# A change to a kernel

A Trainium2 kernel in raw Bass. Each change is traced through the code before it is run; then its result is given, and at the end why.

## The inputs

From the reference program:

~~~python
D_MODEL = 1024
BATCH = 1
SEQ = 256
DEPTH = 2
HEAD_DIM = 64
N_TOK_HEADS = 12
N_KV_HEADS = 3
GQA_GROUP = N_TOK_HEADS // N_KV_HEADS
N_MEM_HEADS = 4
N_MEM = 256
Q_W = N_TOK_HEADS * HEAD_DIM
KV_W = N_KV_HEADS * HEAD_DIM
QM_W = N_MEM_HEADS * HEAD_DIM
IN_W = Q_W + 2 * KV_W + QM_W
MIX_WIDTH = Q_W + QM_W
D_FF = -(-8 * D_MODEL // (3 * 256)) * 256
N_MIXERS = 3
BLOCK = 128
A_RADIUS = 128
C_GROUPS = ((128, 1), (512, 4), (2048, 16))
ROPE_THETA = 500000.0
ROPE_DIMS = HEAD_DIM // 4
AXIAL_THETA = 10000.0
GRID_W = 64
EPS = 1e-6
N_A = (DEPTH + 2) // N_MIXERS
N_B = (DEPTH + 1) // N_MIXERS
ATTN_SCALE = HEAD_DIM ** -0.5
Q_BLOCK = 128
D_FF_2 = 2816
NEG_BIG = -1e30
FORCE_SCORE = 1e9
A_HEADS = 6
A_Q_RANK = 192
A_KV_RANK = 128
A_NOPE = 64
A_ROPE = 32
A_V = 64
B_HEADS = 6
B_KV_GROUPS = 2
B_HPG = B_HEADS // B_KV_GROUPS
B_DH = 64
B_ROT = B_DH // 4
CMP_LEN = 32
CMP_STRIDE = 16
SLC_LEN = 64
SLC_TOPN = 16
WINDOW = 512
C_HEADS = 4
C_DH = 32
C_ROT = C_DH // 4
def setup_inputs(seed=0):
    out = dict(first_inputs(seed))
    for name, value in second_inputs(seed + 1).items():
        if name != "x":
            out[name + "_2"] = value
    return out
def setup_inputs(seed=0):
    import zlib
    import numpy as np
    out = dict(_drawn_inputs(seed))
    spreads = {}
    factors = {'mem_norm_g': 4.317,
     'attn_sink': 8.0,
     'qk_norm_g': 8.0,
     'g_ffn_pre': 2.711,
     'g_ffn_post': 3.699,
     'ffn1_norm_2': 8.0,
     'mix_norm_2': 7.398,
     'mla_q_norm_2': 8.0,
     'mla_kv_norm_2': 8.0,
     'nsa_pe_k_2': 8.0,
     'nsa_pe_v_2': 6.298,
     'nsa_phi_k1_2': 4.716,
     'nsa_phi_k2_2': 4.316,
     'diff_lq1_2': 8.0,
     'diff_lk1_2': 8.0,
     'diff_lq2_2': 8.0,
     'diff_lk2_2': 8.0,
     'diff_sub_norm_2': 55.524,
     'ffn2_norm_2': 8.0,
     'final_norm_2': 8.262}
    for name, (base, spread) in spreads.items():
        noise = np.random.default_rng([zlib.crc32(name.encode()), seed]).standard_normal(out[name].shape)
        drawn = base * np.exp(spread * noise) if base else spread * noise
        out[name] = jnp.asarray(drawn.astype(out[name].dtype))
    for name, factor in factors.items():
        out[name] = (out[name] * factor).astype(out[name].dtype)
    return out
~~~

## The kernel

This version passes the check below. Parts that the changes do not touch are left out, as marked.

~~~python
from contextlib import ExitStack
import concourse.bass as bass
from concourse import mybir
import numpy as np
F32 = mybir.dt.float32
F32R = mybir.dt.float32r
BF16 = mybir.dt.bfloat16
I32 = mybir.dt.int32
ALU = mybir.AluOpType
ACT = mybir.ActivationFunctionType
AX = mybir.AxisListType
P = 128
SEQ = 256
NT = SEQ // P
D = 1024
KC = D // P
DFF = 2816
NG = DFF // 256
UW = 2048
RING = 3
# ... lines 21 to 38 left out
N_CMP, CMP_LEN, CMP_STRIDE = 15, 32, 16
# ... lines 40 to 42 left out
FULL, CAUSAL, BAND = "full", "causal", "band"
# ... lines 44 to 74 left out
        self.name, self.sem, self.noted, self.n = name, sem, noted, 0
    def mark(self, key=None, by=1):
        self.n += by
        self.noted[self.name, key] = self.n
        return by
    def at(self, key):
        return self.noted.get((self.name, key), 1)
class Unit:
    def __init__(self, q, k, first, end, value):
        self.q, self.k, self.first, self.end, self.value = q, k, first, end, value
# ... lines 85 to 127 left out
def second_part():
# ... lines 129 to 153 left out
    for i in range(B_H // 2):
        for j, (k, v) in enumerate(((19, B_VS), (21, B_VW))):
# ... lines 156 to 176 left out
def build(nc, a, noted):
    with ExitStack() as ctx:
# ... lines 179 to 186 left out
        w_hi = [sb(f"w_hi{s}", UW, F32R) for s in range(RING)]
        w_lo = [sb(f"w_lo{s}", UW, F32R) for s in range(RING)]
        x_at = sb("x", NT * D)
        h_at = sb("h", NT * D)
        xt = sb("xt", 2 * KC * SEQ, F32R)
        xt_end = room[0]
        gain = [sb(f"gain{s}", D) for s in range(2)]
        junk_at = room[0]
        junk = sb("junk", D)
# ... lines 196 to 213 left out
        osum = sb("osum", NT * D)
        phi1 = [sb(f"phi1_{w}", CMP_LEN * HD // 2, at=o_base + 4096 * i) for i, w in enumerate("kv")]
# ... lines 216 to 220 left out
        hid_hi = [sb(f"hid_hi{s}", 512, F32R, at=f_base + 2048 * s) for s in range(2)]
        hid_lo = [sb(f"hid_lo{s}", 512, F32R, at=f_base + 2048 * (2 + s)) for s in range(2)]
# ... lines 223 to 231 left out
        h_base = 16512 + 4 * (3 * RING * UW + NT * D)
# ... lines 233 to 239 left out
        hid_c, hid_e = (sb(n, 30, at=m_base + 1376 + 256 * i) for i, n in enumerate(("hid_c", "hid_e")))
# ... lines 241 to 243 left out
        diff_t, diff_r = (sb(n, SEQ, at=xt_end - 2048 * (KC - 3 - i) + 1024)
                          for i, n in enumerate(("diff_t", "diff_r")))
# ... lines 246 to 251 left out
        cmp_max, cmp_coef = (sb(n, 12, at=sink_at + 64 * (i + 1)) for i, n in enumerate(("cmp_max", "cmp_coef")))
        assert max(room[0], mem_end) <= 229368, room[0]
        pair = [ctx.enter_context(nc.psum_tensor(f"pair{i}", [P, 1024], F32)) for i in range(2)]
        bank = [pair[i // 2][:, 512 * (i % 2):512 * (i % 2 + 1)] for i in range(4)] + [
            ctx.enter_context(nc.psum_tensor(f"bank{i}", [P, 512], F32)) for i in range(4, 8)]
        G_B, U_B, ACC = pair[0], pair[1], bank[4:8]
# ... lines 258 to 274 left out
        def columns(w, first):
            return w[:, bass.ds(first, 256)].rearrange("(c p) n -> p c n", p=P)
        def rows(w, first):
            return w[bass.ds(first, 256), :].rearrange("(m p) n -> p m n", p=P)
        def plan_projection(w, parts):
            for first, _ in parts:
                units.append(columns(w, first))
# ... lines 282 to 288 left out
        def plan_ffn(wg, wu, wd, last=False):
            ffns.append((len(units), wg, wu, wd, last))
            units.extend([None] * (3 * NG))
        for l in range(2):
            plan_projection(a["w_mem_kv"][l], ((0, 256), (256, 256)))
            for first, n in GROUPS1:
                for r in range(2):
                    units.append(a["w_in"][l][512 * r:512 * (r + 1), first:first + n]
# ... lines 297 to 338 left out
        squares, head_squares, rstd_ready = sig("squares"), sig("head_squares"), sig("rstd_ready")
        rows_ready, turned, turned_hi, turned_lo = (
            sig(n) for n in ("rows_ready", "turned", "turned_hi", "turned_lo"))
        proj_out, prep_ready, small_act = sig("proj_out"), sig("prep_ready"), sig("small_act")
        heads_turned, heads_out_a, heads_out_v = (
            sig(n) for n in ("heads_turned", "heads_out_a", "heads_out_v"))
        blocks_ready, heads_normed = sig("blocks_ready"), sig("heads_normed")
# ... lines 346 to 362 left out
        def slot(i, first, last, lo=0, hi=SEQ):
            src, at = slot_home(i)
            return src[first:last, (i - at) * SEQ + lo:(i - at) * SEQ + hi]
# ... lines 366 to 371 left out
        def window_slots(w):
            src, first = slot_home(w.slot)
            at = (w.slot - first) * SEQ
            return src[0:w.rows, at:at + SEQ * len(w.sources)]
        def both(tile, t, kind):
            lo, w = scores_at(kind, t)
            return tile[:, :].rearrange("p (u s) -> p u s", u=2)[:, :, lo:lo + w]
# ... lines 379 to 396 left out
        def scores_at(kind, t):
            ix = [i for i, b in enumerate(BLOCKS[kind]) if b[0] == t]
# ... lines 399 to 429 left out
                        load(u + 6 + 3 * j, columns(wu, 512 * i + 256 * (j + 2)), i)
                        load(u + 7 + 3 * j, rows(wd, 512 * i + 256 * (j + 1)), i)
                load(u + 29, columns(wg, 256 * 10))
                load(u + 30, columns(wu, 256 * 10))
                load(u + 31, rows(wd, 256 * 9))
                load(u + 32, rows(wd, 256 * 10))
                u += 3 * NG
            for t in range(NT):
                sp.wait_ge(rows_ready.sem, rows_ready.at(("final", t)))
                sp.dma_start(a["out"][0, P * t:P * (t + 1), :], h[:, t, :]).then_inc(out_stored, 16)
            sp.wait_ge(out_stored, 16 * NT)
        @block.gpsimd
        def _(pool):
            def zero(view, key):
                pool.memset(view, 0.0).then_inc(pool_order.sem, pool_order.mark(key))
            def load_gain(j):
                if j >= 2:
                    pool.wait_ge(prep_ready.sem, prep_ready.at(GAIN_USED[j - 2]))
                pool.dma_start(gain[j % 2][:, :], gains[j].partition_broadcast(P))\
                    .then_inc(gain_landed[j % 2], 16)
            def power(scales, key, source=squares):
                pool.wait_ge(source.sem, source.at(key))
                for lo, hi, n in scales:
                    pool.tensor_scalar(sumsq[:, lo:hi], sumsq[:, lo:hi], 1.0 / n, EPS, ALU.mult,
                                       ALU.add).then_inc(pool_order.sem, pool_order.mark())
                pool.wait_ge(pool_order.sem, pool_order.n)
                lo, hi = scales[0][0], scales[-1][1]
                pool.tensor_tensor(rstd[:, lo:hi], sumsq[:, lo:hi], half[:, lo:hi], ALU.pow)\
                    .then_inc(rstd_ready.sem, rstd_ready.mark(key))
            pool.memset(half[:, :], -0.5).then_inc(pool_order.sem, pool_order.mark())
            pool.memset(ones[:, :], 1.0).then_inc(pool_order.sem, pool_order.mark("ones"))
            def blocks(l, w):
                pool.wait_ge(heads_out_a.sem, heads_out_a.at((l, True, ("kc 1", "vc 1")[w])))
                if w == 0:
                    pool.wait_ge(prep_ready.sem, prep_ready.at(("pe_t", l)))
                    pool.wait_ge(prep_ready.sem, prep_ready.at(("heads", l, "kw")))
                b4 = blk[w][:, :].rearrange("p (o g n) -> p g n o", o=16, g=B_G)
                for q in range(2):
                    rows_ = slice(HD * q, HD * (q + 1))
                    kc = kcv_t[:, SEQ * (2 * w + 1 - q):SEQ * (2 * w + 3 - q)].rearrange("p (g s) -> p g s", g=B_G)
                    for c in range(2):
                        seg = kc[rows_, :, 16 * c:16 * c + 240].rearrange("p g (n o l) -> p g n o l", o=8, l=2)
                        term = pe_t[rows_, 16 * w + 8 * c:16 * w + 8 * c + 8]
                        for g in range(B_G):
                            pool.tensor_tensor(
                                b4[rows_, g, :, 8 * c:8 * c + 8], seg[:, g, :, :, q],
                                term.unsqueeze(1).to_broadcast([HD, N_CMP, 8]), ALU.add)\
                                .then_inc(blocks_ready.sem, blocks_ready.mark((l, w)))
            def norm_heads():
                pool.wait_ge(rstd_ready.sem, rstd_ready.n)
                col, n, g, j_ = QK_PIECES["q 23"]
                tab = qk_table[:, :].rearrange("p (w t j s f) -> p w t j s f", w=2, t=NT, j=4, s=2)
                def steps(t):
                    qk = proj[:, t, col:col + HD * n].rearrange("p (h d) -> p h d", d=HD)
                    factor = head_factors(g, j_, t, n)
                    q4 = proj[:, t, col:col + HD * n].rearrange("p (h s f) -> p h s f", h=n, s=2)
                    x1, x2 = q4[:, :, :, 0:16], q4[:, :, :, 16:32]
                    c1, s1, c2, s2 = (tab[:, 0, t, j].unsqueeze(1).to_broadcast([P, n, 2, 16]) for j in range(4))
                    t1, t2 = (osum[:, o:o + 32 * n].rearrange("p (h s f) -> p h s f", h=n, s=2)
                              for o in (256 * t, 256 * t + 128))
                    return [(qk, qk, factor.to_broadcast([P, n, HD]), ALU.mult),
                            (t1, x1, s1, ALU.mult), (t2, x2, s2, ALU.mult), (x1, x1, c1, ALU.mult),
                            (x1, x1, t2, ALU.subtract), (x2, x2, c2, ALU.mult), (x2, x2, t1, ALU.add)]
                for i, pair in enumerate(zip(steps(0), steps(1))):
                    for out, in0, in1, op in pair:
                        if i:
                            pool.wait_ge(heads_normed.sem, heads_normed.n - 1)
                        pool.tensor_tensor(out, in0, in1, op).then_inc(heads_normed.sem, heads_normed.mark("q 23"))
            def norm(j, source=squares):
                c = norm_column(j)
                power([(c, c + 2, D)], ("norm", j), source)
            def norm_halves(j):
                c = norm_column(j)
                for t in range(NT):
                    power([(c + t, c + t + 1, D)], ("norm", j, t), head_squares)
            norm(0)
            pool.dma_start(qk_gain[:, :], a["qk_norm_g"][0].rearrange("a b -> (a b)").partition_broadcast(P))\
                .then_inc(tables_landed, 16)
            pool.dma_start(sink[:, :], a["attn_sink"][0].partition_broadcast(P)).then_inc(tables_landed, 16)
            pool.dma_start(posi[:, :], a["positions_2"][0].rearrange("(t p) -> p t", p=P),
                           allow_slow_non_contiguous=True)\
                .then_inc(tables_landed, 16)
            load_gain(0)
            load_gain(1)
            for l in range(2):
                norm(1 + 4 * l)
                if l == 1:
                    for g in range(2):
                        power([(32 + 16 * g, 48 + 16 * g, HD)], ("qk", g), head_squares)
                    norm_heads()
                norm_halves(2 + 4 * l)
                if l:
                    load_gain(3)
                norm(3 + 4 * l)
                norm_halves(4 + 4 * l)
                load_gain(2 + 2 * l)
            for l in range(2):
                norm(9 + 3 * l)
                if l:
                    pool.wait_ge(turned_lo.sem, turned_lo.at(("o2", 0, 7)))
# ... lines 530 to 544 left out
                for w, which in enumerate("kv"):
# ... lines 546 to 565 left out
        def _(act):
            def split_hi(u, i=0):
# ... lines 568 to 571 left out
                act.activation(w_hi[s][:, 0:filled(u)], raw[s][:, 0:filled(u)], ACT.Copy).then_inc(hi_ready, 1)
# ... lines 573 to 579 left out
                for p in range(4):
                    act.wait_ge(turned.sem, turned.at((name, p)))
                    if used and p == 0:
                        act.wait_ge(unit_used, used)
                    for e in range(2):
                        c = 2 * p + e
                        act.activation(hi_half(to, c), TURN[p][:, SEQ * e:SEQ * (e + 1)], ACT.Copy,
                                       scale=gain_t(j, c))\
                           .then_inc(turned_hi.sem, turned_hi.mark((name, p)))
            def projection(u0, parts, col0, k0, j, after=None, home=None):
                n = norm_column(j)
                factor = [rstd[:, n + t:n + t + 1] for t in range(NT)]
                for k, (first, new) in enumerate(parts):
                    if u0 + k + AHEAD < TOTAL:
                        split_hi(u0 + k + AHEAD)
                    act.wait_ge(unit_used, u0 + k + 1)
                    if k == 0:
                        act.wait_ge(rstd_ready.sem, rstd_ready.at(("norm", j)))
                    src = (home[k] if home else ACC[(k0 + k) % 4])[:, :].rearrange("p (t n) -> p t n", t=NT)
                    col = col0 + first + 256 - new
                    for t in range(NT):
                        act.activation(proj[:, t, col:col + new], src[:, t, 256 - new:], ACT.Copy,
                                       scale=factor[t])\
                           .then_inc(proj_out.sem, proj_out.mark(("unit", u0 + k)))
                    if after and k in after:
                        after[k]()
            def first_projection(u0, l):
                n = norm_column(1 + 4 * l)
                for k in range(6):
                    g = k // 2
                    first, width = GROUPS1[g]
                    split_hi(u0 + k + AHEAD)
                    if k % 2 == 0:
                        continue
                    if k == 5:
                        for name in ("q 45", "k 12", "k 01"):
                            copy_windows(part, l, name)
                    act.wait_ge(unit_used, u0 + k + 1)
                    if g == 0:
                        act.wait_ge(rstd_ready.sem, rstd_ready.at(("norm", 1 + 4 * l)))
                    for t in range(NT):
                        src = ACC[2 * (g % 2) + t][:, 0:width]
                        if l == 1 and g < 2:
                            o = 1024 * g + 512 * t
                            act.activation(osum[:, o:o + 512], src, ACT.Square, scale=rstd[:, n + t:n + t + 1])\
                               .then_inc(small_act.sem, small_act.mark(("qk squares", g)))
                    for t in range(NT):
                        act.activation(proj[:, t, first:first + width], ACC[2 * (g % 2) + t][:, 0:width], ACT.Copy,
                                       scale=rstd[:, n + t:n + t + 1])\
                           .then_inc(proj_out.sem, proj_out.mark(("unit", u0 + k)))
            def out_projection(u0, norm=False):
                def squares_out(t, b):
                    c = 16 + 2 * t + b
                    act.activation(junk[:, 0:512], out_bank(False, t, b), ACT.Square,
                                   accum_out=sumsq[:, c:c + 1])\
                       .then_inc(squares.sem, squares.mark(("piece", l, t, b)))
                    act.wait_ge(squares.sem, squares.n)
                for k in range(3):
                    split_hi(u0 + k + AHEAD)
                if norm:
                    act.wait_ge(unit_used, u0 + 3)
                    squares_out(0, 0)
                    squares_out(1, 0)
                    act.wait_ge(o_half, l + 1)
                    squares_out(0, 1)
                    act.wait_ge(unit_used, u0 + 4)
                    squares_out(1, 1)
                split_hi(u0 + 3 + AHEAD)
            def ffn(f):
                u0, _, _, _, last = ffns[f]
                base = NG * f
                def gate_cross_out(g, p):
                    act.wait_ge(unit_used, gate_done(u0, g))
                    act.activation(by_m(gate_sum[p]), cross_half(G_B), ACT.Copy).then_inc(gate_cross, 1)
                def group(g, p, first=False):
                    if not first:
                        gate_cross_out(g, p)
                    act.wait_ge(gates_ready, base + g + 1)
                    act.activation(act_g[p][:, :], hid[p][:, :], ACT.Silu).then_inc(silu_ready, 1)
                    act.wait_ge(unit_used, gate_done(u0, g) + 1)
                    act.activation(by_m(up_sum[p]), cross_half(U_B), ACT.Copy).then_inc(up_cross, 1)
                    act.wait_ge(hidden_ready, base + g + 1)
                    act.activation(hid_hi[p][:, :], hid[p][:, :], ACT.Copy).then_inc(hidden_hi, 1)
                split_hi(u0 + 2)
                gate_cross_out(0, 0)
                split_hi(u0 + 3)
                group(0, 0, True)
                split_hi(u0 + 4)
                split_hi(u0 + 5)
                group(1, 1)
                split_hi(u0 + 6)
                with act.Fori(0, 4) as i:
                    for j in range(2):
                        split_hi(u0 + 7 + 3 * j, i)
                        split_hi(u0 + 8 + 3 * j, i)
                        group(2 * i + j + 2, j)
                        split_hi(u0 + 9 + 3 * j, i)
                split_hi(u0 + 31)
                split_hi(u0 + 32)
                group(10, 0)
# ... lines 680 to 688 left out
            def attend(part, l, hooks={}):
# ... lines 690 to 693 left out
                def exps(n, u):
                    for t in range(NT):
                        lo, w = scores_at(part.pairs[n].kind, t)
                        c = 4 * n + 2 * u + t
                        act.activation(probs[n % 3][:, 512 * u + lo:512 * u + lo + w],
                                       S_B[n % 2][:, 512 * u + lo:512 * u + lo + w], ACT.Exp,
# ... lines 700 to 756 left out
            for l in range(2):
# ... lines 758 to 762 left out
                projection(u, ((0, 256), (256, 256)), W_IN1, 2, 0, {0: turn_x},
                           [ACC[2] if l == 0 else bank[3], ACC[3]])
# ... lines 765 to 775 left out
                for t in range(NT):
# ... lines 777 to 780 left out
                    for b in range(2):
                        c = 16 + 2 * t + b
                        act.activation(junk[:, 256:768], ACC[2 * t + b][:, :], ACT.Square,
# ... lines 784 to 790 left out
            for l in range(2):
# ... lines 792 to 797 left out
                def latent_squares():
                    act.wait_ge(proj_out.sem, proj_out.n)
                    for t in range(NT):
                        for o, (lo, hi) in ((12, (0, A_QR)), (14, (A_QR, A_QR + A_KVR))):
                            act.activation(junk[:, 512:512 + hi - lo], proj[:, t, lo:hi], ACT.Square,
# ... lines 803 to 816 left out
                def gates():
                    act.wait_ge(proj_out.sem, proj_out.n)
# ... lines 819 to 877 left out
        def _(dve):
# ... lines 879 to 881 left out
            def split_lo(u, i=0):
                s = u % RING
                dve.wait_ge(hi_ready, u + 1 + 6 * i)
                dve.tensor_tensor(w_lo[s][:, 0:filled(u)], raw[s][:, 0:filled(u)],
                                  w_hi[s][:, 0:filled(u)].bitcast(F32), ALU.subtract)\
# ... lines 887 to 896 left out
            def projection(u0, n, prepare=None):
                for k in range(n):
                    if prepare and k:
                        dve.wait_ge(proj_out.sem, proj_out.at(("unit", u0 + k - 1)))
# ... lines 901 to 903 left out
                if prepare:
                    dve.wait_ge(proj_out.sem, proj_out.at(("unit", u0 + n - 1)))
# ... lines 906 to 919 left out
            def ffn(f):
# ... lines 921 to 926 left out
                def gates(g, p, first=False):
                    if not first:
# ... lines 929 to 933 left out
                def group(g, p):
# ... lines 935 to 942 left out
                    dve.tensor_tensor(hid_lo[p][:, :], hid[p][:, :], hid_hi[p][:, :].bitcast(F32),
# ... lines 944 to 954 left out
                link(dve.tensor_copy(rstd_rows, ACC[0][:, 0:SEQ]), prep_ready, ("rstd rows", f))
                gates(0, 0, True)
                group(0, 0)
# ... lines 958 to 960 left out
                group(1, 1)
                split_lo(u0 + 6)
                with dve.Fori(0, 4) as i:
                    for j in range(2):
# ... lines 965 to 967 left out
                        group(2 * i + j + 2, j)
# ... lines 969 to 972 left out
                group(10, 0)
# ... lines 974 to 1080 left out
            link(dve.tensor_copy(gains_t[:, 0:8], ACC[3][:, 0:8]), prep_ready, "gains_t")
# ... lines 1082 to 1118 left out
            for l in range(2):
                if l == 0:
                    dve.wait_ge(small_mm.sem, small_mm.at("all gains_t"))
                    link(dve.tensor_copy(gains_t[:, 8:88], ACC[1][:, 8:88]), prep_ready, "all gains_t")
                split_lo(u + 2)
                turn_lo(("mix", l), 1 + 4 * l)
                split_lo(u + 3)
                def rotate_heads(col, n, *names):
                    v = heads(proj[:, :, col:col + HD * n], n)
                    def table(j):
                        w = cst[:, C_RP:C_RP + 32].rearrange("p (t k f) -> p t k f", t=NT, k=2)[:, :, j, :]
                        return w.unsqueeze(2).to_broadcast([P, NT, n, 8])
                    rotate(v[:, :, :, 0:8], v[:, :, :, 8:16], table(0), table(1), [P, NT, n, 8],
                           prep_ready)
                    for name in names:
                        prep_ready.mark(("piece", l, name), 0)
                def sum_heads(g):
                    dve.wait_ge(small_act.sem, small_act.at(("qk squares", g)))
                    link(dve.tensor_reduce(sumsq[:, 32 + 16 * g:48 + 16 * g],
                                           osum[:, 1024 * g:1024 * (g + 1)].rearrange("p (x d) -> p x d", d=HD),
                                           AX.X, ALU.add), head_squares, ("qk", g))
                def norm_heads(name):
                    col, n, g, j_ = QK_PIECES[name]
                    w = 0 if n == 4 else 1
                    m = 32 * n
                    tab = qk_table[:, :].rearrange("p (w t j s f) -> p w t j s f", w=2, t=NT, j=4, s=2)
                    def steps(t):
                        qk = proj[:, t, col:col + HD * n].rearrange("p (h d) -> p h d", d=HD)
                        factor = head_factors(g, j_, t, n)
                        q4 = proj[:, t, col:col + HD * n].rearrange("p (h s f) -> p h s f", h=n, s=2)
                        x1, x2 = q4[:, :, :, 0:16], q4[:, :, :, 16:32]
                        c1, s1, c2, s2 = (tab[:, w, t, j].unsqueeze(1).to_broadcast([P, n, 2, 16])
                                          for j in range(4))
                        t1, t2 = (junk[:, o:o + m].rearrange("p (h s f) -> p h s f", h=n, s=2)
                                  for o in (256 * t, 256 * t + 128))
                        return [(qk, qk, factor.to_broadcast([P, n, HD]), ALU.mult),
                                (t1, x1, s1, ALU.mult), (t2, x2, s2, ALU.mult), (x1, x1, c1, ALU.mult),
                                (x1, x1, t2, ALU.subtract), (x2, x2, c2, ALU.mult), (x2, x2, t1, ALU.add)]
                    dve.wait_ge(rstd_ready.sem, rstd_ready.at(("qk", g)))
                    pairs = list(zip(steps(0), steps(1)))
                    for i, pair in enumerate(pairs):
                        for out, in0, in1, op in pair:
                            if i:
                                dve.wait_ge(dve_order.sem, dve_order.n - 1)
                            ins = dve.tensor_tensor(out, in0, in1, op)
                            if i < len(pairs) - 1:
                                ins.then_inc(dve_order.sem, dve_order.mark())
                            else:
                                dve.wait_ge(dve_order.sem, dve_order.n)
                                ins.then_inc(prep_ready.sem, prep_ready.mark(("piece", l, name)))
                part = (FIRST0, FIRST1)[l]
                u += 2
                split_lo(u + AHEAD)
# ... lines 1172 to 1195 stand in the diff
                attend(part, l)
                dve.wait_ge(gain_landed[0], 16 * (l + 1))
                for k in range(3):
                    split_lo(u + k + AHEAD)
                def out_scaled(t, b):
                    cols = slice(512 * b, 512 * (b + 1))
                    link(dve.tensor_tensor(osm[:, t, cols], out_bank(False, t, b), gain[0][:, cols], ALU.mult),
                         prep_ready, ("osum", l))
                for t in range(NT):
                    dve.wait_ge(squares.sem, squares.at(("piece", l, t, 0)))
                    out_scaled(t, 0)
                for t in range(NT):
                    dve.wait_ge(squares.sem, squares.at(("piece", l, t, 1)))
                    sum_squares(2, 2 + 4 * l, t)
                    out_scaled(t, 1)
                    add_norm(2 + 4 * l, ("ffn", l), t)
                turn_lo(("ffn", l), 3 + 4 * l)
                split_lo(u + 3 + AHEAD)
                u += 4
                ffn(l)
                u += 3 * NG
                n = norm_column(3 + 4 * l)
                dve.wait_ge(gain_landed[1], 16 * (l + 1))
                following = ("mix", 1) if l == 0 else ("ffn1", 0)
                def scaled(t, b):
                    cols = slice(512 * b, 512 * (b + 1))
                    link(dve.scalar_tensor_tensor(osm[:, t, cols], ACC[2 * t + b][:, :],
                                                  rstd[:, n + t:n + t + 1], gain[1][:, cols], ALU.mult,
                                                  ALU.mult), prep_ready, ("fsum", l))
                dve.wait_ge(squares.sem, squares.at(("half", l, 0, 0)))
                scaled(0, 0)
                dve.wait_ge(squares.sem, squares.at(("half", l, 0, 1)))
                sum_squares(2, 4 + 4 * l, 0)
                scaled(0, 1)
                add_norm(4 + 4 * l, following, 0)
                dve.wait_ge(squares.sem, squares.at(("half", l, 1, 1)))
                sum_squares(2, 4 + 4 * l, 1)
                scaled(1, 0)
                scaled(1, 1)
                add_norm(4 + 4 * l, following, 1)
            def add_ffn(f, following):
                for b in range(2):
                    if b:
                        dve.wait_ge(unit_used, u)
                    else:
                        dve.wait_ge(half_used, f + 1)
                    for t in range(NT):
                        xs = x[:, t, 512 * b:512 * (b + 1)]
                        dve.scalar_tensor_tensor(xs, ACC[2 * t + b][:, :], half_rstd[:, t:t + 1], xs,
# ... lines 1245 to 1248 left out
            for l in range(2):
# ... lines 1250 to 1263 left out
                def latents():
                    dve.wait_ge(rstd_ready.sem, rstd_ready.at(("latent", l)))
                    for t in range(NT):
                        for o, (lo, hi) in ((12, (0, A_QR)), (14, (A_QR, A_QR + A_KVR))):
                            link(dve.scalar_tensor_tensor(proj[:, t, lo:hi], proj[:, t, lo:hi],
                                                          rstd[:, o + t:o + t + 1], small[:, lo:hi],
# ... lines 1270 to 1344 left out
                def compressed_out():
                    dve.wait_ge(small_mm.sem, small_mm.at(("cmp2", l)))
                    k3 = k_cmp[:, :].rearrange("p (i u n) -> p i u n", u=2, n=N_CMP)
                    for u, g, first, count in ((0, 0, 0, 2), (0, 1, 2, 1), (1, 0, 0, 1), (1, 1, 1, 2)):
                        rows_ = slice(HD * u, HD * (u + 1))
                        dve.tensor_copy(k3[rows_, first:first + count, u, :],
# ... lines 1351 to 1354 left out
                def diff_sums(c):
                    dve.wait_ge(task_out_a.sem, task_out_a.at((l, "back", c)))
                    lo = 4 * c - 8
                    link(dve.tensor_reduce(sumsq[:, lo:lo + 4],
                                           junk[:, 512:768].rearrange("p (i d) -> p i d", d=HD), AX.X, ALU.add),
                         head_squares, ("sub", l, c))
                def diff_norm(c):
                    dve.wait_ge(rstd_ready.sem, rstd_ready.at(("sub", l, c)))
                    v = diff_r[:, :].rearrange("p (i d) -> p i d", d=HD)
                    lo = 4 * c - 8
                    link(dve.tensor_tensor(v, v, rstd[:, lo:lo + 4].unsqueeze(2)
# ... lines 1366 to 1435 left out
        def _(pe):
# ... lines 1437 to 1449 left out
            def turn_halves(name, freed=None):
                for t in range(NT):
                    for p in range(4):
                        pe.wait_ge(prep_ready.sem, prep_ready.at(("rows", name, p, t)))
                        if freed and t == 0 and p == 3:
                            pe.wait_ge(proj_out.sem, proj_out.at(freed))
# ... lines 1456 to 1464 left out
            def three(out, hi, lo, w_h, w_l, first, last):
                pe.matmul(out, hi, w_h, start=first, stop=False)
                pe.matmul(out, lo, w_h, start=False, stop=False)
                return pe.matmul(out, hi, w_l, start=False, stop=last)
            def first_unit(out):
                for t in range(NT):
# ... lines 1471 to 1473 left out
                    for c in range(KC):
                        if t == 0 and c % 2 == 0:
                            pe.wait_ge(turned_hi.sem, turned_hi.at(("mem", c // 2)))
                        pe.matmul(o, xt_chunk(t, hi_half(memt, c)), w_hi[0][:, 256 * c:256 * (c + 1)],
                                  start=(c == 0), stop=False)
                    for c in range(KC):
                        if t == 0 and c % 2 == 0:
                            pe.wait_ge(turned_lo.sem, turned_lo.at(("mem", c // 2)))
                        pe.matmul(o, xt_chunk(t, lo_half(memt, c)), w_hi[0][:, 256 * c:256 * (c + 1)],
# ... lines 1483 to 1485 left out
                    for c in range(KC):
                        last = pe.matmul(o, xt_chunk(t, hi_half(memt, c)), w_lo[0][:, 256 * c:256 * (c + 1)],
                                         start=False, stop=(c == KC - 1))
                last.then_inc(unit_used, 1)
            def projection(u0, n, k0, src=xt, seq=0, pieces=None, before=None, banks=None):
                order = range(KC)
                for k in range(n):
# ... lines 1493 to 1495 left out
                    if u0 + k == 0:
                        first_unit(ACC[k0 % 4])
                        continue
                    pe.wait_ge(lo_ready, u0 + k + 1)
                    if seq + k >= 4:
                        pe.wait_ge(proj_out.sem, proj_out.at(("unit", u0 + k - 4)))
                    for t in range(NT):
                        for c in order:
                            if pieces and k == 0 and t == 0 and c % 2 == 0:
                                pe.wait_ge(turned_lo.sem, turned_lo.at((pieces, c // 2)))
                            out = (banks or ACC)[(k0 + k) % 4]
                            last = three(out[:, 256 * t:256 * (t + 1)],
                                         xt_chunk(t, hi_half(src, c)), xt_chunk(t, lo_half(src, c)),
                                         w_hi[s][:, 256 * c:256 * (c + 1)], w_lo[s][:, 256 * c:256 * (c + 1)],
                                         c == order[0], c == order[-1])
                    last.then_inc(unit_used, 1)
            def first_projection(u0, pieces, windows):
                for k in range(6):
                    s, g, r = (u0 + k) % RING, k // 2, k % 2
                    n = GROUPS1[g][1]
                    if k in windows:
                        windows[k]()
                    pe.wait_ge(lo_ready, u0 + k + 1)
                    if g and r == 0:
                        pe.wait_ge(proj_out.sem, proj_out.at(("unit", u0 + 1 if g == 2 else u0 - 1)))
                    for c in range(4):
                        if g == 0 and c % 2 == 0:
                            pe.wait_ge(turned_lo.sem, turned_lo.at((pieces, 2 * r + c // 2)))
                        for i, (x_part, w_part) in enumerate(((hi_half, w_hi), (lo_half, w_hi), (hi_half, w_lo))):
                            for t in range(NT):
                                last = pe.matmul(ACC[2 * (g % 2) + t][:, 0:n],
                                                 xt_chunk(t, x_part(xt, 4 * r + c)),
                                                 w_part[s][:, n * c:n * (c + 1)],
                                                 start=(r == 0 and c == 0 and i == 0),
                                                 stop=(r == 1 and c == 3 and i == 2))
                    last.then_inc(unit_used, 1)
            def ffn(f, pieces):
                u0 = ffns[f][0]
                base = NG * f
                def wide(u, i, out, first=False):
                    s = u % RING
                    pe.wait_ge(hi_ready, u + 1 + 6 * i)
                    w = [v[s][:, :].rearrange("p (c n) -> p c n", c=KC) for v in (w_hi, w_lo)]
                    for j in range(2 * KC):
                        m, c = (j // KC, j % KC) if first else (j % 2, j // 2)
                        if first and m == 0 and c % 2 == 0:
                            pe.wait_ge(turned_lo.sem, turned_lo.at((pieces, c // 2)))
                        pe.matmul(out[:, 512 * m:512 * (m + 1)], w[0][:, c, P * m:P * (m + 1)],
                                  xt[:, 2 * SEQ * c:2 * SEQ * (c + 1)], start=(c == 0), stop=False)
                    pe.wait_ge(lo_ready, u + 1 + 6 * i)
                    for c in range(KC):
                        for m in range(2):
                            last = pe.matmul(out[:, 512 * m + SEQ:512 * (m + 1)], w[1][:, c, P * m:P * (m + 1)],
                                             hi_half(xt, c), start=False, stop=(c == KC - 1))
                    return last
                def gate_up(u, i, g):
                    pe.wait_ge(gate_summed, base + g)
                    wide(u, i, G_B).then_inc(unit_used, 1)
                    pe.wait_ge(up_summed, base + g)
                    wide(u + 1, i, U_B).then_inc(unit_used, 1)
                def down(u, i, g, p, first, last_group):
                    s = u % RING
# ... lines 1558 to 1572 stand in the diff
                wide(u0, 0, G_B, True).then_inc(unit_used, 1)
                wide(u0 + 1, 0, U_B).then_inc(unit_used, 1)
                pe.wait_ge(prep_ready.sem, prep_ready.at(("diagonal", f)))
                pe.matmul(ACC[0][:, 0:SEQ], ones[:, :], rstd_diag, start=True, stop=True)\
                  .then_inc(small_mm.sem, small_mm.mark(("rstd rows", f)))
                gate_up(u0 + 2, 0, 1)
                pe.wait_ge(prep_ready.sem, prep_ready.at(("rstd rows", f)))
                down(u0 + 4, 0, 0, 0, True, False)
                with pe.Fori(0, 4) as i:
                    for j in range(2):
                        gate_up(u0 + 5 + 3 * j, i, 2 * i + j + 2)
                        down(u0 + 7 + 3 * j, i, 2 * i + j + 1, 1 - j, False, False)
                gate_up(u0 + 29, 0, 10)
                down(u0 + 31, 0, 9, 1, False, False)
                down(u0 + 32, 0, 10, 0, False, True)
            def bank_free(part, l, task):
                prev = part.before(task)
                if prev is None:
                    return
                if prev[0] == "windows":
                    sgn = heads_out[part.windows[prev[1]].by]
                    pe.wait_ge(sgn.sem, sgn.at((l, part is SECOND, prev[1])))
                elif prev[0] == "back":
                    pe.wait_ge(task_out_a.sem, task_out_a.at((l, *prev)))
                elif prev[0] == "forth":
                    pe.wait_ge(turned_lo.sem, turned_lo.at(("o2", l, prev[1])))
                else:
                    pe.wait_ge(task_out_v.sem, task_out_v.at((l, *prev)))
            def turn_windows(part, l, name, ready=()):
                w = part.windows[name]
                if name not in part.early and name not in part.opening:
                    bank_free(part, l, ("windows", name))
                elif name in part.early and part.early.index(name) >= 4:
                    prev = part.early[part.early.index(name) - 4]
                    sgn = heads_out[part.windows[prev].by]
                    pe.wait_ge(sgn.sem, sgn.at((l, part is SECOND, prev)))
                for sgn, key in ready:
                    pe.wait_ge(sgn.sem, sgn.at(key))
                for m, (src, col) in enumerate(w.sources):
                    for t in range(NT):
                        out = window_bank(part, name)[:, SEQ * m + P * t:SEQ * m + P * (t + 1)]
                        last = pe.transpose(out[0:w.rows, :], token_rows(src, t, col, w.rows), ident)
                last.then_inc(heads_turned.sem, heads_turned.mark((l, part is SECOND, name)))
            def out_half(l, second, u0, k, t):
                s = (u0 + k) % RING
                r, b = OUT_ROWS[second][k // 2], k % 2
                order = [c for c in (ORDER1, ORDER2)[second] if c // 4 == r]
                if t == 0:
                    pe.wait_ge(lo_ready, u0 + k + 1)
                for c in order:
# ... lines 1623 to 1625 left out
                    last = three(out_bank(second, t, b), xt_chunk(t, hi_half(xt, c)), xt_chunk(t, lo_half(xt, c)),
                                 w_hi[s][:, w], w_lo[s][:, w], k < 2 and c == order[0],
# ... lines 1628 to 1632 left out
            def attend(part, l, task_of, ready, last_unit):
                second = part is SECOND
                N = len(part.pairs)
                def scores(n):
# ... lines 1637 to 1640 left out
                    else:
                        for i, name in enumerate(part.early):
# ... lines 1643 to 1649 left out
                    if masks:
                        for t in range(NT):
                            lo, width = scores_at(pr.kind, t)
                            first = 0 if pr.kind == BAND and t else 3 * P - width
                            for u in range(2):
                                pe.matmul(out[:, 512 * u + lo:512 * u + lo + width], ident_b[:, :],
                                          masks_b[:, first:first + width], start=(t == 0), stop=False)
                    for t in range(NT):
                        lo, width = scores_at(pr.kind, t)
                        for u, unit in enumerate(pr.units):
                            last = pe.matmul(out[:, 512 * u + lo:512 * u + lo + width],
                                             slot(unit.q, unit.first, unit.end, P * t, P * (t + 1)),
                                             slot(unit.k, unit.first, unit.end, 0, width),
# ... lines 1663 to 1679 left out
                def values(n):
# ... lines 1681 to 1699 left out
                    for t in range(NT):
                        first = P * t if pr.kind == CAUSAL else 0
                        for u, unit in enumerate(pr.units):
                            src, col = unit.value
                            last = pe.matmul(o[u][:, first:SEQ], token_rows(src, t, col, HD),
                                             probs_t[n % 2][:, 512 * u + SEQ * t:512 * u + SEQ * (t + 1) - first],
# ... lines 1706 to 1727 left out
            def keep_busy(n):
                for _ in range(n):
                    pe.matmul(ACC[2][:, 0:P], ones[:, :], ones[:, :], start=True, stop=True)
# ... lines 1731 to 1734 left out
            pe.transpose(ACC[3][:, 0:8], proj_at[0:8, 512:640], ident[0:8, 0:8])\
# ... lines 1736 to 1740 left out
            def turn_first():
                pe.wait_ge(rows_landed, 16 * (len(gain_rows) - 1))
                pe.transpose(ACC[1][:, 0:88], proj_at[0:88, 512:640], ident[0:88, 0:88])\
# ... lines 1744 to 1746 left out
            for l in range(2):
# ... lines 1748 to 1750 left out
                else:
                    pe.wait_ge(up_summed, NG)
                    projection(u, 1, 3, memt, banks=bank[0:4])
                    turn_halves(("mix", l), ("unit", u))
# ... lines 1755 to 1759 left out
                def windows(*names):
                    ready = {"mem k": (proj_out, ("unit", u)), "q 45": (prep_ready, ("piece", l, "q 45")),
# ... lines 1762 to 1767 left out
                attend(part, l, None, {"mem q": [(proj_out, ("unit", u - 1))],
                                       "q 01": [(prep_ready, ("piece", l, "q 01")), (proj_out, ("unit", u - 1))],
# ... lines 1770 to 1778 left out
            for l in range(2):
# ... lines 1780 to 1824 left out
                def task_of(task):
# ... lines 1826 to 1866 left out
                    else:
                        pe.wait_ge(prep_ready.sem, prep_ready.at(("p_cmp", l)))
                        for u_ in range(2):
                            for t in range(NT):
                                lo = 30 * (2 * which + u_) + N_CMP * t
                                last = pe.transpose(out[:, SEQ * u_ + P * t:SEQ * u_ + P * (t + 1)],
                                                    s_cmp[:, lo:lo + P], ident)
# ... lines 1874 to 1878 left out
                attend(SECOND, l, task_of,
                       {"latent q 2": [(prep_ready, ("latent heads", l)), (proj_out, ("unit", u - 1))],
                        "latent q 4": [(prep_ready, ("latent heads", l))],
                        "kc 0": [(prep_ready, ("heads", l, "kc")), (proj_out, ("unit", u - 1))], "ks": [(prep_ready, ("heads", l, "ks"))],
# ... lines 1883 to 1894 left out
def kernel(**inputs):
# ... lines 1896 to 1899 left out
    def program(noted):
# ... lines 1901 to 1907 left out
        tensors["out"] = nc.dram_tensor("out_x", (1, SEQ, D), F32, kind="ExternalOutput").ap()
# ... lines 1909 to 1915 left out
~~~

## The check

Each version is built for the chip and then run in the instruction-level simulator with its race detector on. The run must end, and the outputs must be finite and agree with the reference within bounds. A version can fail by a data race, a semaphore race, a deadlock, NaN or inf, wrong values, a read of memory that it has not written, or a refusal by the build. The simulator fills memory that was never written with NaN and refuses most reads of bytes that still belong to an earlier tile.

## Change 1, to the kernel above

~~~diff
--- before.py
+++ after.py
@@ -1172,24 +1172,26 @@
                 if l == 0:
                     tables()
                 split_lo(u + 1 + AHEAD)
-                dve.wait_ge(proj_out.sem, proj_out.at(("unit", u + 1)))
                 if l == 0:
+                    dve.wait_ge(proj_out.sem, proj_out.at(("unit", u + 1)))
                     rotate_heads(Q0 + 512, 4 + N_KV, "q 45", "k")
                     split_lo(u + 2 + AHEAD)
                 else:
                     sum_heads(0)
                     split_lo(u + 2 + AHEAD)
+                    dve.wait_ge(proj_out.sem, proj_out.at(("unit", u + 1)))
                     norm_heads("q 45")
                     norm_heads("k")
                 copy_windows(part, l, "mem k")
                 split_lo(u + 3 + AHEAD)
-                dve.wait_ge(proj_out.sem, proj_out.at(("unit", u + 3)))
                 if l == 0:
+                    dve.wait_ge(proj_out.sem, proj_out.at(("unit", u + 3)))
                     rotate_heads(Q0, 8, "q 01", "q 23")
                     split_lo(u + 4 + AHEAD)
                 else:
                     sum_heads(1)
                     split_lo(u + 4 + AHEAD)
+                    dve.wait_ge(proj_out.sem, proj_out.at(("unit", u + 3)))
                     norm_heads("q 01")
                 split_lo(u + 5 + AHEAD)
                 u += 6
@@ -1558,15 +1560,15 @@
                     pe.wait_ge(lo_ready, u + 1 + 6 * i)
                     pe.wait_ge(hidden_lo, base + g + 1)
                     for i1 in range(2):
-                        for m in range(2):
-                            for k, (h_part, w_part) in enumerate(((hid_hi, w_hi), (hid_lo, w_hi), (hid_hi, w_lo))):
-                                for i2 in range(2):
-                                    t, b = (i1, i2) if last_group and f < 2 else (i2, i1)
-                                    lo = SEQ * m + P * t
-                                    last = pe.matmul(ACC[2 * t + b][:, :], h_part[p][:, lo:lo + P],
-                                                     w_part[s][:, D * m + 512 * b:D * m + 512 * (b + 1)],
-                                                     start=first and m == 0 and k == 0,
-                                                     stop=last_group and m == 1 and k == 2)
+                        for i2 in range(NT):
+                            t, b = (i1, i2) if last_group and f < 2 else (i2, i1)
+                            for m in range(2):
+                                lo = SEQ * m + P * t
+                                last = three(ACC[2 * t + b][:, :], hid_hi[p][:, lo:lo + P],
+                                             hid_lo[p][:, lo:lo + P],
+                                             w_hi[s][:, D * m + 512 * b:D * m + 512 * (b + 1)],
+                                             w_lo[s][:, D * m + 512 * b:D * m + 512 * (b + 1)],
+                                             first and m == 0, last_group and m == 1)
                         if last_group and i1 == 0:
                             last.then_inc(half_used, 1)
                     last.then_inc(unit_used, 1)
~~~

### Trace

1. The diff, hunk by hunk.
 - DVE, after `split_lo(u + 1 + AHEAD)`: the wait on `proj_out` at `("unit", u + 1)` moves into both branches. With l == 1 it now stands after `sum_heads(0)` and `split_lo(u + 2 + AHEAD)`. Touches `osum[0:1024]`, `sumsq[32:48]`, `w_lo`, semaphores `small_act`, `head_squares`, `proj_out`.
 - DVE, second block: the wait on `("unit", u + 3)` moves the same way behind `sum_heads(1)` and `split_lo(u + 4 + AHEAD)`. Touches `osum[1024:2048]`, `sumsq[48:64]`, the same semaphores.
 - PE `down`: the loops over m, k and i2 become i2, m and `three`. Touches ACC[0..3], `hid_hi`, `hid_lo`, `w_hi`, `w_lo`, `half_used`, `unit_used`.

2. l == 0 branches. The wait is the first statement of each branch, where it stood before, followed by `rotate_heads`. Nothing runs between the old and the new place, so the instruction stream for l == 0 is identical.

3. l == 1, first block: does `sum_heads(0)` read anything that only `proj_out` covered? It reads `osum[:, 0:1024]`, written by ACT as `o = 1024 * g + 512 * t`, for t = 0 and 1, each incrementing `small_act` under `("qk squares", 0)`. The recorded value is that of the second mark, and `sum_heads` waits for it. It writes `sumsq[:, 32:48]`, which is not the column that ACT's scaling reads (`rstd`). The direct operands are covered.

4. `split_lo(u + 2 + AHEAD)` before the wait: it waits on `hi_ready`, raised by ACT's `split_hi` of the same unit. ACT issues, at k = 1, squares, then copies into `proj`, and only at k = 2 `split_hi(u0 + 2 + AHEAD)`. ACT needs nothing from the moved DVE instructions to get there beyond what it needed before, so no cycle is visible. `norm_heads("q 45")` still stands behind the wait for unit u + 1, so its own `proj` reads are ordered.

5. l == 1, second block, direct operands: `sum_heads(1)` waits on `("qk squares", 1)`, which ACT marks at k = 3, and reads `osum[:, 1024:2048]`. `norm_heads("q 01")` is after the wait for unit u + 3. DVE itself is covered here too.

6. The waits also protected whoever follows `head_squares`. Who does? Pool runs, for l == 1:
 `for g in range(2): power([(32 + 16 * g, 48 + 16 * g, HD)], ("qk", g), head_squares)` and then `norm_heads()`.
 Pool's `norm_heads` begins with `pool.wait_ge(rstd_ready.sem, rstd_ready.n)` and nothing else. `rstd_ready` is incremented by Pool itself. Its first pair is `(qk, qk, factor..., ALU.mult)` in place on `proj[:, t, col:col + HD * n]`, for the piece "q 23". Inside it, later waits are on `heads_normed` only, also Pool's own.

7. Which unit writes "q 23"? The l == 0 line `rotate_heads(Q0, 8, "q 01", "q 23")` stands behind unit u + 3 and covers 512 columns from Q0. `GROUPS1` is left out, but ACT's square writes 512 columns per t for g < 2, and the group read at k = 3 is g = 1. So "q 23" comes from ACT's copies at k = 3, marked `("unit", u0 + 3)`.

8. The ACT order at k = 3, with l == 1:
 square t = 0 and square t = 1 into `osum[1024:2048]`, both incrementing `small_act`; then copy t = 0 and copy t = 1 into `proj[:, t, first:first + width]`, incrementing `proj_out`.
 The `small_act` value that DVE awaits is reached after the second square. Both copies are still to come.

9. The chain before the change: copies → `proj_out` → DVE wait → `sum_heads(1)` → `head_squares` → Pool `power` → `norm_heads`. Pool was ordered after the copies only through DVE.
 After the change: squares → `small_act` → `sum_heads(1)` → `head_squares` → Pool. DVE's `proj_out` wait for u + 3 comes after the increment that Pool awaits, so it passes nothing on.

10. Could another edge close it? DVE before `sum_heads(1)` has the unit u + 1 wait and `copy_windows(part, l, "mem k")`; both concern work earlier than ACT's k = 3 copies. The `split_lo(u + 4 + AHEAD)` comes after `sum_heads(1)`, so its `hi_ready` wait does not help Pool. Pool's earlier waits are `norm(1 + 4 * l)`, on `squares`, and `("qk", 0)`, both older. No printed Pool wait names `proj_out`. The Trainium skill's overview says that engines are independent and synchronise only through semaphores; a square's increment says nothing of the copy queued behind it.

11. The access pair is therefore ACT's write of `proj[:, t, Q0+256...]` at k = 3 against Pool's read and write of the same bytes. By time, two 512-wide copies take well over a microsecond, while DVE's 1024-element reduce and Pool's few small ops fill a similar span, so correct numbers might even come out. The order is nevertheless absent.

12. PE `down`: for each (t, b), m = 0 then m = 1, each with hi·hi, lo·hi, hi·lo. `three` gives `start` only to the first matmul, so a bank starts once, at m = 0 of the first group, and stops at the last matmul of m = 1. One group fills a whole bank, so `first_mm` clears no neighbour. For i1 = 0 with `last_group and f < 2`, t = 0 and both b finish; otherwise b = 0 and both t finish; then `half_used`, as before. The `lo_ready` and `hidden_lo` waits stand ahead. Six products per bank as before, so this hunk holds.

13. Weighing: the `down` rewrite and the l == 0 branches hold. The second moved wait removes the only printed order between ACT's copies and Pool's "q 23" work, on every schedule, and the race detector is expected to report it. Wrong values are only possible behind that. The forecast is a data race on `proj`.

Verdict before the run: it fails with a data race (chance of passing: 6 in 100).

### Result

The version failed with a data race.

~~~text
RaceCondition: Single-core race (core 0)
READ(proj_89) without proper synchronization with prior op WRITE(proj_89) which is Activation instruction #234, but this READ is only synchronized with Activation instructions through #233.
Prior Instruction I-1365 : ACT Activation out=[dt.float32@proj_89_set:[[4580, 128], [1, 512]]] in=[dt.float32@bank6_set:[[512, 128], [1, 512]], 0, dt.float32@rstd_68_set+74:[[96, 128], [1, 1]], 0] func=ActivationFunctionType.Copy  update:S[proj_out]++1
Current Instruction I-756 :  PL TensorTensor wait:S[rstd_ready]>=10 out=[dt.float32@proj_89_set+256:[[4580, 128], [1, 256]]] in=[dt.float32@proj_89_set+256:[[4580, 128], [1, 256]], dt.float32@rstd_68_set+52:[[96, 128], [1, 4], [0, 64]]] op=AluOpType.mult  update:S[heads_normed]++1
~~~

## Trying a fix

Steps 6 to 11 found this. I-1365 is the ACT copy of t = 0 into `proj` columns 0 to 511, ACT #234. I-756 is Pool's first "q 23" multiply, from column 256, ordered only through #233. Pool itself must wait for unit u + 3 of layer 1.

~~~diff
--- before.py
+++ after.py
@@ -478,4 +478,5 @@
             def norm_heads():
                 pool.wait_ge(rstd_ready.sem, rstd_ready.n)
+                pool.wait_ge(proj_out.sem, proj_out.at(("unit", ffns[1][0] - 7)))
                 col, n, g, j_ = QK_PIECES["q 23"]
                 tab = qk_table[:, :].rearrange("p (w t j s f) -> p w t j s f", w=2, t=NT, j=4, s=2)
~~~

Six input units and four output units precede `ffns[1][0]`, so subtracting 7 names input unit 3, whose recorded count covers both copies. Only ACT is seen to raise `proj_out`, and it needs no later Pool work to reach those copies, so neither a semaphore race nor a cycle appears. DVE's moved waits stay. The risk is a different unit count in left-out planning lines, giving a wrong key, or a hidden second race. Chance of passing: 91 in 100.

The patched version passed the check.

The pass confirms that Pool's wait covers both copies; no chip ran it. It cures the race, adds no needless order and keeps DVE's moved waits. It does not by itself prove that `- 7` names exactly unit u + 3: some planning lines are left out, and a later key could pass. DVE's printed `u += 6` and `u += 4` before `ffn(l)` agree with it. "Pool itself must wait" is too strong: DVE's wait put back before `sum_heads(1)` would also do, giving up that move. The `down` hunk was not tested alone.

## Why change 1 failed

The deciding rule is the Trainium skill's, from its architecture overview: engines synchronise only through semaphores, and unsynced access to one memory is a real hazard. Before the change, DVE's wait for unit u + 3 stood ahead of `sum_heads(1)`, so `head_squares` carried the order of the copies on to Pool. After it, `head_squares` carries only the order of the squares, which ACT issues before the copies. A chip could thus scale `proj` before the copy lands, though timing may hide it.

The trace in hindsight. The forecast was right. Steps 8 and 9 decided it, and they hold. Step 7 rested on `GROUPS1`, which is left out; the message bears out the 512-wide write and a read inside it. Step 10 lists DVE's work before `sum_heads(1)` incompletely: `norm_heads("q 45")`, `norm_heads("k")` and `split_lo` up to `u + 3 + AHEAD` stand there too. ACT's matching `split_hi` precedes the k = 3 squares, so the conclusion stands, though the body of `copy_windows` is not printed. The timing in step 11 stays untested.

To carry over. When a wait is moved below a signalling instruction on one engine, check every engine that waits on that signal, directly or through another engine: it may have relied on the moved wait for bytes that the signalling instruction itself does not touch.
